# A change to a kernel

A Trainium2 kernel in raw Bass for eight cores. Each change is traced through the code before it is run; then its result is given, and at the end why.

## The inputs

From the reference program:

~~~python
D_MODEL = 1024
BATCH = 8
SEQ = 8192
DEPTH = 1
DEC_BATCH = 32
DEC_SEQ = 2048
PAST_LEN = 128
MIX_WIDTH = D_MODEL
W_A = MIX_WIDTH // 2
W_B = MIX_WIDTH - W_A
HEAD_DIM = 64
N_HEADS_A = W_A // HEAD_DIM
N_HEADS_B = W_B // HEAD_DIM
CONV_A = 3
CONV_B = 31
RMS_EPS = 1e-6
LN_EPS = 1e-5
IN_COLS = 4 * W_A + 3 * W_B
SPLITS = (W_A, 2 * W_A, 3 * W_A, 4 * W_A, 4 * W_A + W_B, 4 * W_A + 2 * W_B)
kernel_name = "hybrid_gated_conv_conformer_encoder"
def setup_inputs(seed: int = 0) -> dict:
    key = jax.random.key(seed)
    ks = jax.random.split(key, 16)
    f32 = jnp.float32
    D = D_MODEL
    x_prompt = jax.random.normal(ks[0], (BATCH, SEQ, D), f32)
    x_sample = jax.random.normal(ks[1], (DEC_BATCH, DEC_SEQ, D), f32)
    c_prompt = jax.random.normal(ks[2], (BATCH, D), f32)
    c_sample = jax.random.normal(ks[3], (DEC_BATCH, D), f32)
    norm_g = 1.0 + 0.02 * jax.random.normal(ks[4], (DEPTH, D), f32)
    w_ada = jax.random.normal(ks[5], (DEPTH, D, 3 * D), f32) * (D ** -0.5)
    b_ada = 0.02 * jax.random.normal(ks[6], (DEPTH, 3 * D), f32)
    w_in = jax.random.normal(ks[7], (DEPTH, D, IN_COLS), f32) * (D ** -0.5)
    conv_a_w = jax.random.normal(ks[8], (DEPTH, CONV_A, W_A), f32) * (CONV_A ** -0.5)
    conv_b_w = jax.random.normal(ks[9], (DEPTH, CONV_B, W_B), f32) * (CONV_B ** -0.5)
    conv_b_b = 0.02 * jax.random.normal(ks[10], (DEPTH, W_B), f32)
    ln_g = 1.0 + 0.02 * jax.random.normal(ks[11], (DEPTH, W_B), f32)
    ln_b = 0.02 * jax.random.normal(ks[12], (DEPTH, W_B), f32)
    w_out = jax.random.normal(ks[13], (DEPTH, MIX_WIDTH, D), f32) * (MIX_WIDTH ** -0.5)
    final_g = 1.0 + 0.02 * jax.random.normal(ks[14], (D,), f32)
    return {"x_prompt": x_prompt, "x_sample": x_sample, "c_prompt": c_prompt, "c_sample": c_sample,
            "norm_g": norm_g, "w_ada": w_ada, "b_ada": b_ada, "w_in": w_in,
            "conv_a_w": conv_a_w, "conv_b_w": conv_b_w, "conv_b_b": conv_b_b,
            "ln_g": ln_g, "ln_b": ln_b, "w_out": w_out, "final_g": final_g}
~~~

## The kernel

This version passes the check below. Parts that the changes do not touch are left out, as marked.

~~~python
import contextlib
import numpy as np
import concourse.bass as bass
import concourse.mybir as mybir
from concourse.bass_utils import run_bass_kernel_spmd
F32 = mybir.dt.float32
BF16 = mybir.dt.bfloat16
AF = mybir.ActivationFunctionType
ALU = mybir.AluOpType
D = 1024
NT = 512
WA_ = 512
INC = 3584
KB = 31
KA = 3
RMS_EPS = 1e-6
LN_EPS = 1e-5
N_CORES = 8
# ... lines 19 to 25 stand in the diff
        self.nc = nc
        self.stack = stack
        self.sems = {}
        self.count = {}
        self.streams = {e: [] for e in self.ENGINES}
        self.waited = {e: {} for e in self.ENGINES}
# ... lines 32 to 36 left out
        self.touch = {}
# ... lines 38 to 73 left out
    def op(self, eng, fn, reads=(), writes=(), signal=True):
        self._touch(reads, writes)
        self._need(eng, self._deps(eng, reads, writes))
        self.pending[eng].append((tuple(reads), tuple(writes)))
        if signal:
            self.count[eng] += 1
            v = self.count[eng]
            sem = self.sems[eng]
            self.streams[eng].append(lambda e, fn=fn, sem=sem: fn(e).then_inc(sem, 1))
            ev = (eng, v)
            for rs, ws in self.pending[eng]:
                for b in rs:
                    self.readers.setdefault(b, []).append(ev)
                for b in ws:
                    self.lastw[b] = ev
                    self.readers[b] = []
            self.pending[eng] = []
        else:
            self.streams[eng].append(lambda e, fn=fn: fn(e))
    def dma(self, eng, fn, reads=(), writes=(), semkey=None):
        self._touch(reads, writes)
        self._sem(semkey)
        self._need(eng, self._deps(eng, reads, writes))
        self.count[semkey] += 16
        v = self.count[semkey]
        sem = self.sems[semkey]
        self.streams[eng].append(lambda e, fn=fn, sem=sem: fn(e).then_inc(sem, 16))
        ev = (semkey, v)
        for b in reads:
            self.readers.setdefault(b, []).append(ev)
        for b in writes:
            self.lastw[b] = ev
            self.readers[b] = []
        return ev
# ... lines 108 to 117 left out
class Ring:
    def __init__(self, name, bufs, tracker):
        self.name, self.bufs, self.t = name, bufs, tracker
        self.pinned = set()
    def next(self, pin=False):
        cands = [j for j in range(len(self.bufs)) if j not in self.pinned]
        j = min(cands, key=lambda j: self.t.touch.get((self.name, j), -1 + 0.001 * j))
        self.t.clock += 1
        self.t.touch[(self.name, j)] = self.t.clock
        if pin:
            self.pinned.add(j)
        return self.bufs[j], (self.name, j)
    def unpin(self, key):
        self.pinned.discard(key[1])
def build_nc(seq_tiles=SEQ_TILES):
# ... lines 133 to 135 left out
    mac_seq, mac_first, mac_last, mac_halo = [], [], [], []
    nb = 0
    for s, n in enumerate(seq_tiles):
        for t in range(n // 2):
            mac_seq.append(s)
            mac_first.append(t == 0)
            mac_last.append(t == n // 2 - 1)
            if t == n // 2 - 1:
                mac_halo.append(None)
            else:
                mac_halo.append(nb)
                nb += 1
    HC = 16 * nb
    nc = bass.Bass("TRN2", target_bir_lowering=False)
    x_d = nc.dram_tensor("x", [ntiles * NT, D], F32, kind="ExternalInput").ap()
    cT_d = nc.dram_tensor("cT", [D, nseq], F32, kind="ExternalInput").ap()
    ng_d = nc.dram_tensor("ngT", [128, 8], F32, kind="ExternalInput").ap()
    wada_d = nc.dram_tensor("w_ada", [D, 3 * D], F32, kind="ExternalInput").ap()
    badaT_d = nc.dram_tensor("b_adaT", [128, 24], F32, kind="ExternalInput").ap()
# ... lines 155 to 161 stand in the diff
    wout_d = nc.dram_tensor("w_out", [D, D], F32, kind="ExternalInput").ap()
    fg_d = nc.dram_tensor("fg", [1, D], F32, kind="ExternalInput").ap()
    y_d = nc.dram_tensor("y", [ntiles * NT, D], F32, kind="ExternalOutput").ap()
    gate_d = nc.dram_tensor("gate_scratch", [nseq, D], F32).ap()
# ... lines 166 to 172 stand in the diff
        def sb(name, shape, dt):
            return st.enter_context(nc.sbuf_tensor(name, shape, dt))
        def ps(name, shape, dt):
            return st.enter_context(nc.psum_tensor(name, shape, dt))
# ... lines 177 to 186 stand in the diff
        ga = sb("ga", [128, 4, PH, 128], BF16)
        gb = sb("gb", [128, 4, PH, 128], BF16)
        XN = Ring("xn", [sb("xn%d" % i, [128, PH, 128], BF16) for i in range(2)], T)
        BR = Ring("br", [sb("br%d" % i, [128, PH, 128], BF16) for i in range(2)], T)
        SQ = Ring("sq", [sb("sq%d" % i, [128, NT], BF16) for i in range(2)], T)
        cbb_bc = sb("cbb_bc", [128, 512], F32)
        mask = sb("mask", [128, 16], F32)
        ident = sb("ident", [128, 128], BF16)
        mhalf = sb("mhalf", [128, 8], F32)
        cT_sb = sb("cT_sb", [128, 8, nseq], F32)
        scT = sb("scT", [128, 8, 32], F32)
        ngT = sb("ngT_sb", [128, 8], F32)
        badaT = sb("badaT_sb", [128, 24], F32)
        caT = sb("caT_sb", [128, 4 * KA], F32)
        lng = sb("lng_sb", [128, 4], F32)
        lnb = sb("lnb_sb", [128, 4], F32)
        gsT = sb("gsT", [128, 8, nseq], F32)
        shT = sb("shT", [128, 8, nseq], F32)
        fg_bc = sb("fg_bc", [128, D], F32)
        gate_bc = sb("gate_bc", [128, D], F32)
        xs = sb("xs", [128, 4, D + 2], BF16)
# ... lines 208 to 214 left out
        TPT = [sb("tp%d" % i, [128, NT + 2], F32) for i in range(5)]
        TP = Ring("tp", [t[:, 0:NT] for t in TPT], T)
        WS = Ring("ws", [sb("ws%d" % i, [128, 256], F32) for i in range(3)], T)
        PB = Ring("pb", [ps("pb%d" % i, [128, NT], F32) for i in range(8)], T)
# ... lines 219 to 224 left out
        def small_load(t, d, key):
            T.dma("sync", lambda e: e.dma_start(out=t[:], in_=d), writes=[key], semkey=("ld", key))
        small_load(cT_sb, cT_d.rearrange("(k p) s -> p k s", p=128), "cT")
        identf, ifkey = TP.next(pin=True)
# ... lines 229 to 231 left out
        for xb in XB.bufs:
            T.op("vector", lambda e, xb=xb: e.memset(xb[:, D:D + 1], float(np.sqrt(RMS_EPS * D))), writes=["xeps"])
        T.op("gpsimd", lambda e: e.memset(mhalf[:], -0.5), writes=["mhalf"])
        T.op("gpsimd", lambda e: e.memset(mask[:], 0.5), writes=["mask"])
        T.op("gpsimd", lambda e: e.affine_select(out=mask[:], in_=mask[:], compare_op=ALU.is_ge, fill=0.0,
# ... lines 237 to 247 stand in the diff
            st_, keys = win_st[n % 3]
            T.dma("sync", lambda e: e.dma_start(out=st_.rearrange("p (k c) -> p k c", k=4),
                                                in_=win_d[kh * 512:(kh + 1) * 512, blk * NT:(blk + 1) * NT].rearrange("(k p) c -> p k c", p=128)),
                  writes=keys, semkey=("wl", n % 3))
        def win_round(n, eng="gpsimd"):
            blk, kh = win_order[n]
            st_, keys = win_st[n % 3]
            T.op(eng, lambda e: e.tensor_copy(out=w_in_sb[:, 4 * kh:4 * kh + 4, blk * NT:(blk + 1) * NT], in_=st_.rearrange("p (k c) -> p k c", k=4)),
                 reads=keys, writes=[("w_in", blk, kh)])
        wo_st = {}
        def wo_load(n):
            kc, c = divmod(n, 4)
            w, wkey = wo_st[n] = WS.next(pin=True)
            T.dma("sync", lambda e: e.dma_start(out=w[:], in_=wout_d[kc * 128:(kc + 1) * 128, c * 256:(c + 1) * 256]),
                  writes=[wkey], semkey=("ws", wkey[1]))
        def wx_load(kc):
            xbuf, xkey = wo_st[kc] = XB.next(pin=True)
            T.dma("sync", lambda e: e.dma_start(out=xbuf[:, 0:D], in_=wout_d[kc * 128:(kc + 1) * 128, :]), writes=[xkey], semkey=("xl", xkey[1]))
# ... lines 266 to 279 left out
        def wg_store(s, n):
            T.dma("sync", lambda e: e.dma_start(out=wg_d[s - 1][:, n * 256:(n + 1) * 256], in_=wob[:, n % 2 * 256:n % 2 * 256 + 256]),
                  reads=[("wob", n % 2), "scT"], writes=[("wg", s, n)], semkey=("wgs", n % 2))
# ... lines 283 to 289 left out
        def wg_load(s, k):
            T.dma("sync", lambda e: e.dma_start(out=w_out_sb[:, 2 * k:2 * k + 2, :].rearrange("p k c -> p (k c)"),
                                                in_=wg_d[s - 1][:, k * 2 * D:(k + 1) * 2 * D]),
                  reads=[("wg", s, n) for n in range(8 * k, 8 * k + 8)], writes=[("w_out", kc, c) for kc in (2 * k, 2 * k + 1) for c in range(4)],
                  semkey=("wgl", k))
        a_bufs = {}
        def a_load(i, subs=range(4), after=()):
            m, q = divmod(i, 2)
            for sub in subs:
                xbuf, xkey = XB.next(pin=True)
                T.dma("sync", lambda e, xbuf=xbuf, r=4 * q + sub: e.dma_start(out=xbuf[:, 0:D], in_=x_v[m, r]),
                      reads=list(after), writes=[xkey], semkey=("xl", xkey[1]))
# ... lines 302 to 322 left out
        def xbar(i, sub):
            hT = hTb[i % 2]
            T.dma("sync", lambda e: e.dma_start_transpose(out=hT[:, :, sub * 128:(sub + 1) * 128], in_=xs[:, sub, 0:D]),
                  reads=[("xs", sub)], writes=[("hTs", i % 2, sub)], semkey=("xt", i % 2, sub))
# ... lines 327 to 345 left out
        def mod_load(kc, third, pin=False, after=()):
            xbuf, xkey = XB.next(pin=pin)
            T.dma("sync", lambda e: e.dma_start(out=xbuf[:, 0:D], in_=wada_d[kc * 128:(kc + 1) * 128, third * D:(third + 1) * D]),
                  reads=list(after), writes=[xkey], semkey=("xl", xkey[1]))
# ... lines 350 to 381 left out
        mbuf, mkey = TP.next(pin=True)
        T.op("vector", lambda e: e.tensor_copy(out=mbuf[:], in_=mbank[:]), reads=[mbkey], writes=[mkey])
        PB.unpin(mbkey)
        mt, mtkey = PB.next()
        for b in range(4):
            T.op("tensor", lambda e, b=b: e.transpose(out=mt[:, b * 128:(b + 1) * 128], in_=mbuf[:, b * 128:(b + 1) * 128], identity=identf),
                 reads=[mkey, ifkey], writes=[mtkey], signal=(b == 3))
        mt5 = mt[:].rearrange("p (b t h c) -> p t h b c", b=4, t=2, h=2)
        for third, dst, dkey in ((1, gsT, "gsT"), (0, shT, "shT")):
            bias = badaT[:, third * 8:third * 8 + 8].rearrange("p (h b) -> p h b", h=2).unsqueeze(3).to_broadcast([128, 2, 4, nseq])
            T.op("vector", lambda e, third=third, dst=dst, bias=bias: e.tensor_tensor(
                out=dst[:].rearrange("p (h b) s -> p h b s", h=2), in0=mt5[:, 1 - third, :, :, 0:nseq], in1=bias, op=ALU.add),
                reads=[mtkey, "badaT"], writes=[dkey])
            if third == 1:
                T.op("vector", lambda e: e.tensor_tensor(out=gsT[:], in0=gsT[:], in1=ngT[:].unsqueeze(2).to_broadcast([128, 8, nseq]), op=ALU.mult),
                     reads=["gsT", "ngT"], writes=["gsT"])
        TP.unpin(mkey)
        TP.unpin(ifkey)
        for kc in range(8):
# ... lines 401 to 407 stand in the diff
            win_load(n + 3)
        a_load(1)
        T.dma("sync", lambda e: e.dma_start(out=wtap, in_=wt_d), writes=gbkeys, semkey=("ld", "wtap"))
        hal = []
        Vkeys = [("t1", j, 1) for j in range(4)] + ["t1h1"]
        def hTh(k):
            return t1[:, k // 2, 1, 0:3, :].rearrange("p r n -> p (r n)")[:, 192 * (k % 2):192 * (k % 2) + HC]
        def halo_load():
            for c0 in range(0, nb, 8):
                xbuf, xkey = XB.next(pin=True)
                nrow = 16 * min(8, nb - c0)
                xn, xnkey = XN.next(pin=True)
                bs = [(m, b) for m, b in enumerate(mac_halo) if b is not None and c0 <= b < c0 + 8]
                for m, b in bs:
                    T.dma("sync", lambda e, xbuf=xbuf, b=b, c0=c0, m=m: e.dma_start(
                        out=xbuf[16 * (b - c0):16 * (b - c0) + 16, 0:D], in_=x_d[(m + 1) * MT:(m + 1) * MT + 16, :]),
                        writes=[(xkey, b)] + ([xkey] if b == c0 else []), semkey=("hl", b))
                hal.append((c0, nrow, xbuf, xkey, xn[:].rearrange("p r c -> p (r c)"), xnkey, [xkey] + [(xkey, b) for m, b in bs]))
        def halo_scale():
            for c0, nrow, xbuf, xkey, xnf, xnkey, keys in hal:
                jb, jkey = TP.next()
                c = a_square(xbuf, keys, TPT[jkey[1]][:].bitcast(BF16)[:, 0:D + 1], jkey, nrow)
                a_scale(xbuf, xkey, xnf, xnkey, c, np_=nrow)
        def halo_turn():
            for k2 in range(8):
                pb, pkey = PB.next()
                pt = pb[:].bitcast(BF16)
                for n, (c0, nrow, xbuf, xkey, xnf, xnkey, keys) in enumerate(hal):
# ... lines 436 to 438 left out
            for c0, nrow, xbuf, xkey, xnf, xnkey, keys in hal:
                XN.unpin(xnkey)
            segs = {}
            for m, b in enumerate(mac_halo):
                if b is not None:
                    lo, hi = segs.get(mac_seq[m], (16 * b, 16 * b))
                    segs[mac_seq[m]] = (min(lo, 16 * b), max(hi, 16 * b + 16))
            hkeys = [("hh", kc) for kc in range(8)]
            for mt_, op in ((gsT, ALU.mult), (shT, ALU.add)):
                for s, (lo, hi) in segs.items():
                    hv = t1[:, :, 1, 0:3, :].rearrange("p j r n -> p j (r n)").rearrange("p j (k c) -> p j k c", k=2)[:, :, :, lo:hi]
# ... lines 450 to 476 stand in the diff
            T.dma("sync", lambda e: e.dma_start(out=w[:], in_=wc_d[h]), reads=[("wcd", h)], writes=[wkey], semkey=("wcl", wkey[1]))
            wc_slot[h] = (w, [wkey], wkey)
        gate_st = {}
        def gate_load(kc, after=()):
            gate_st[kc] = mod_load(kc, 2, pin=True, after=after)
        def gate_piece(kc):
            if kc == 0:
                gate_st["bank"] = PB.next(pin=True)
                gate_st["bias"] = TP.next(pin=True)
                bb, bk = gate_st["bias"]
                for q in range(4):
                    T.dma("sync", lambda e, q=q: e.dma_start(out=bb[32 * q:32 * q + nseq, 0:256], in_=bgate_d[:, q * 256:(q + 1) * 256]),
                          writes=[(bk, q)] + ([bk] if q == 0 else []), semkey=("gb", q))
            bank, bkey = gate_st["bank"]
            xbuf, xkey = gate_st[kc]
            for q in range(4):
                T.op("tensor", lambda e, q=q: e.matmul(
                    bank[32 * q:32 * q + 32, 0:256], lhsT=scT[:, kc, :], rhs=xbuf[:, q * 256:(q + 1) * 256],
                    start=(kc == 0), stop=(kc == 7), tile_position=(0, 32 * q)),
                    reads=["scT", xkey], writes=[bkey], signal=(q == 3))
            XB.unpin(xkey)
            if kc == 7:
                bb, bk = gate_st["bias"]
                for q in range(4):
# ... lines 501 to 503 left out
                    T.dma("sync", lambda e, q=q: e.dma_start(out=gate_d[:, q * 256:(q + 1) * 256], in_=bb[32 * q:32 * q + nseq, 0:256]),
                          reads=[bk, (bk, q)], writes=[("gate_d", q)], semkey=("st_gate", q))
                TP.unpin(bk)
                PB.unpin(bkey)
        def load_gate(s):
            T.dma("sync", lambda e: e.dma_start(out=gate_bc[:], in_=gate_d[s:s + 1, :].partition_broadcast(128)),
                  reads=[("gate_d", q) for q in range(4)], writes=["gate_bc"], semkey="ld_gate")
        def mm1(i, col0, n=NT):
            bank, bkey = PB.next()
            blk = col0 // NT
            if i is None:
                for kc in range(8):
                    T.op("tensor", lambda e, bank=bank, kc=kc: e.matmul(bank[:, 0:n], lhsT=w_in_sb[:, kc, col0:col0 + 128], rhs=hTh(kc),
                                                                        start=(kc == 0), stop=(kc == 7)),
                         reads=[("w_in", blk, kc // 4), ("hh", kc)] + Vkeys, writes=[bkey], signal=(kc == 7))
                return bank, bkey
            hT = hTb[i % 2]
            for kc in range(8):
                T.op("tensor", lambda e, bank=bank, kc=kc: e.matmul(bank[:, 0:n], lhsT=w_in_sb[:, kc, col0:col0 + 128], rhs=hT[:, kc, 0:n],
                                                                    start=(kc == 0), stop=(kc == 7)),
                     reads=[("w_in", blk, kc // 4), ("hT", i % 2, kc)] + ([("hTs", i % 2, sub) for sub in range(4)] if kc == 7 else []),
                     writes=[bkey], signal=(kc == 7))
            tick()
# ... lines 527 to 535 stand in the diff
                 reads=[tkey, bkey], writes=[("t1", j, q)])
        ready = set()
        def gated_rows(grp, m, q, j):
            if m == nmac - 1 and q == 1:
                return hTb[0][:, 4 * grp + j, :], ("hT", 0, 4 * grp + j)
            return (gb if grp else ga)[:, j, 4 * q:4 * q + 4, :].rearrange("p r n -> p (r n)"), ("gb" if grp else "ga", j, q)
        def ga_mul(i, j, t, tkey, bank, bkey):
            q = i % 2
            gv, gkey = gated_rows(0, i // 2, q, j)
            T.op("vector", lambda e: e.tensor_tensor(out=gv, in0=bank[:], in1=t[:], op=ALU.mult), reads=[tkey, bkey], writes=[gkey])
# ... lines 546 to 552 stand in the diff
                ga_mul(i, j, t, tkey, bank, bkey)
        half = {}
        def pair_half(kind, i, j, h):
            ba, bb_, func, scale = KIND[kind]
            bank, bkey = mm1(i, (bb_ if h else ba) * NT + j * 128)
            if h == 0:
                t, tkey = half[kind] = TP.next(pin=True)
                act_to(t, tkey, bank, bkey, func, scale)
            else:
                t, tkey = half.pop(kind)
                second(kind, i, j, t, tkey, bank, bkey)
                TP.unpin(tkey)
        def pair(kind, i, j):
            pair_half(kind, i, j, 0)
            pair_half(kind, i, j, 1)
        def pair_all(kind, i, mid=None):
            ba, bb_, func, scale = KIND[kind]
            held = []
            for j in range(4):
                bank, bkey = mm1(i, ba * NT + j * 128)
                t, tkey = TP.next(pin=True)
# ... lines 574 to 577 left out
            for j in range(4):
                bank, bkey = mm1(i, bb_ * NT + j * 128)
                t, tkey = held[j]
                second(kind, i, j, t, tkey, bank, bkey)
                TP.unpin(tkey)
        def halo_pair(kind, j):
            ba, bb_, func, scale = KIND[kind]
            if True:
                bank, bkey = mm1(None, ba * NT + j * 128, HC)
                t, tkey = TP.next()
                act_to(t, tkey, bank, bkey, func, scale, HC)
                bank2, bkey2 = mm1(None, bb_ * NT + j * 128, HC)
                if kind == "glu":
                    uh, uhkey = halo_u
                    T.op("vector", lambda e, j=j, t=t, bank2=bank2: e.scalar_tensor_tensor(
                        out=uh[:, j * HC:(j + 1) * HC].rearrange("p (s n) -> p n s", s=PH), in0=t[:, 0:HC].rearrange("p (n s) -> p n s", s=PH),
                        scalar=1.0, in1=bank2[:, 0:HC].rearrange("p (n s) -> p n s", s=PH), op0=ALU.add, op1=ALU.mult),
                        reads=[tkey, bkey2], writes=[(uhkey, j)] + ([uhkey] if j == 0 else []))
                    T.dma("sync", lambda e, j=j: e.dma_start(out=uh_d[j * 128:(j + 1) * 128],
                                                             in_=uh[:, j * HC:(j + 1) * HC].rearrange("p (s n) -> p s n", s=PH)),
                          reads=[uhkey, (uhkey, j)], writes=[("uhd", j)], semkey=("uh", j))
                else:
                    T.op("vector", lambda e, j=j, t=t, bank2=bank2: e.tensor_tensor(
                        out=t1H[:, j, :], in0=bank2[:, 0:HC].rearrange("p (b t) -> p b t", t=16)[:, :, 0],
                        in1=t[:, 0:HC].rearrange("p (b t) -> p b t", t=16)[:, :, 0], op=ALU.mult),
# ... lines 603 to 631 stand in the diff
        def tick():
            for st_ in list(lnq):
                if st_[0]() is None:
                    st_.pop(0)
                if not st_:
                    lnq.remove(st_)
        pend = {}
        zdone = set()
        def conv(m, h):
# ... lines 641 to 652 stand in the diff
            ls, lskey = LS.next(pin=True)
            if h % 2 == 0:
                pend["xn"] = []
            xb_ = pend["xn"]
# ... lines 657 to 671 stand in the diff
                T.op("vector", lambda e: e.reduce_sum(out=ls[:, 0, :], in_=o3(), axis=mybir.AxisListType.X), reads=[ob[1]], writes=[lskey])
            def centre():
                T.op("vector", lambda e: e.scalar_tensor_tensor(out=o3(), in0=bc(0), scalar=-1.0 / 64, in1=o3(), op0=ALU.mult, op1=ALU.add),
                     reads=[ob[1], lskey], writes=[ob[1]])
            def square():
                sqb.extend(SQ.next(pin=True))
                T.op("scalar", lambda e: e.activation(out=sqb[0][:], in_=ob[0], func=AF.Square, scale=0.125), reads=[ob[1]], writes=[sqb[1]])
            def var():
                T.op("vector", lambda e: e.reduce_sum(out=ls[:, 2, :], in_=sqb[0][:].rearrange("p (r c) -> p r c", r=PH), axis=mybir.AxisListType.X),
                     reads=[sqb[1], lskey], writes=[lskey])
                SQ.unpin(sqb[1])
            def scale():
                if h % 2 == 0:
                    if spare(XN) < 1:
                        return False
                    xb_.extend(XN.next(pin=True))
                xn, xnkey = xb_
                T.op("gpsimd", lambda e: e.tensor_scalar(out=ls[:, 1, :], in0=ls[:, 2, :], scalar1=LN_EPS, scalar2=0.0, op0=ALU.add, op1=ALU.add),
# ... lines 690 to 697 left out
            if h % 2 == 1:
                got = []
                def turn():
# ... lines 701 to 705 left out
                    T.dma("sync", lambda e: e.dma_start_transpose(out=br[:], in_=xn[:].rearrange("p r c -> p (r c)")),
                          reads=[xnkey, (xnkey, 0), (xnkey, 1)], writes=[brkey], semkey=("yt", brkey[1]))
# ... lines 708 to 738 left out
        def zb(i, j):
            q = i % 2
            bank, bkey = mm1(i, 3072 + j * 128)
# ... lines 742 to 762 left out
        def conv_a(m, q, j, eng="vector"):
# ... lines 764 to 773 left out
            def tap(k):
# ... lines 775 to 788 left out
        def d_load(m, q, sub):
            xbuf, xkey = XB.next(pin=True)
            T.dma("sync", lambda e: e.dma_start(out=xbuf[:, 0:D], in_=x_v[m, 4 * q + sub]), writes=[xkey], semkey=("xl", xkey[1]))
            d_bufs[(m, q, sub)] = (xbuf, xkey)
        fin = []
        def d_group(m, q, n):
            sub, h = divmod(n, 2)
            r = 4 * q + sub
            bank, bkey = PB.next()
# ... lines 798 to 821 left out
        def d_finish():
# ... lines 823 to 828 left out
            else:
                T.op("vector", lambda e: e.scalar_tensor_tensor(out=xbuf[:, 0:D], in0=xbuf[:, 0:D], scalar=rsE[:, c:c + 1], in1=fg_bc[:],
                                                                op0=ALU.mult, op1=ALU.mult),
# ... lines 832 to 834 left out
        def y_store():
            xbuf, xkey, m, r = stq.pop(0)
            T.dma("sync", lambda e: e.dma_start(out=y_v[m, r], in_=xbuf[:, 0:D]),
                  reads=[xkey], writes=[("ydram", xkey[1])], semkey=("xst", xkey[1]))
            XB.unpin(xkey)
        def last_of_seq(m):
            return mac_last[m] and m + 1 < nmac
# ... lines 842 to 845 left out
            if 1 <= n < 5:
                xbuf, xkey, c = a_bufs[n - 1]
                a_scale(xbuf, xkey, xs[:, n - 1, 0:D], ("xs", n - 1), c)
            if 2 <= n < 6 and i > 2:
                xbar(i, n - 2)
        CONV = (14, 17, 20, 23, 25, 27, 29, 31)
        PERIOD_1 = list(range(40, 44)) + list(range(8, 16)) + list(range(24, 36))
        CONV_0 = tuple(PERIOD_1[p] for p in (0, 1, 3, 5, 7, 9, 11, 14))
        LAST = (9, 11, 13, 15, 33, 35, 25, 26)
        def period(i, ev, lo=0):
            m, q = divmod(i, 2)
            pm = m - 1
            for f in ev.get(lo - 1, ()):
                f()
            order = list(range(lo, 36))
            if i == 1:
                order = PERIOD_1
# ... lines 863 to 883 left out
        def events(i):
            m, q = divmod(i, 2)
            pm = m - 1
            nxt = i + 1 if i + 1 < ntiles else None
            last = i == ntiles - 1
            ev = {}
# ... lines 890 to 902 stand in the diff
            if q == 1:
                cg = LAST if last else CONV if i > 1 else CONV_0
                if i > 1:
                    at(5, wc_load, 0)
# ... lines 907 to 914 stand in the diff
                for n in range(8):
                    at(24 + n, h_mod, nxt, n)
            if pm >= 0:
                for sub in range(4):
                    if last:
                        continue
                    at((-1, -1, 9, 11)[sub], d_load, pm, q, sub)
                    at(18 + 2 * sub, d_pow)
                    at(20 + 2 * sub, d_finish)
                    at(22 + 2 * sub, y_store)
                if q == 1 and last_of_seq(pm) and not last:
                    for k in range(4):
                        at(25 + 2 * k, wg_load, mac_seq[m], k)
                if q == 0:
                    for j in range(4):
                        at(2 * j, conv_a, pm, 0, j)
                        at(25 + 2 * j, conv_a, pm, 1, j)
            if last:
                for j in range(4):
                    at(32 + j, conv_a, m, 0, j)
# ... lines 935 to 957 left out
        turn_tile(1)
        for j in range(4):
            pair("glu", 1, j)
            u_store(1, j)
            if j < 3:
# ... lines 963 to 975 stand in the diff
            for j in range(4):
                halo_pair("glu", j)
        if nb:
            halo_back()
        for n in range(3, 6):
            gate_load(n)
        T.dma("sync", lambda e: e.dma_start(out=cbb_bc[:], in_=cbb_d.partition_broadcast(128)), writes=["cbb"], semkey="ld_cbb")
        T.dma("sync", lambda e: e.dma_start(out=fg_bc[:], in_=fg_d.partition_broadcast(128)), writes=["fg_bc"], semkey="ld_fg")
        if nb:
# ... lines 985 to 997 stand in the diff
        P = PERIOD_1
        for h, p, eng in ((5, 3, "vector"), (6, 4, "vector"), (7, 6, "vector")):
            at(P[p], wc_build, h, eng)
        at(P[8], lambda: TP.unpin(wt2[1]))
        for h, p in enumerate((0, 1, 2, 6, 7, 10, 11, 12)):
            at(P[p], wc_store, h)
        if ntiles > 2:
            for sub in range(4):
                at(P[sub], a_load, 2, (sub,))
            for n in range(5):
                at(P[(2, 3, 4, 5, 7)[n]], a_next, 2, n)
            for sub in range(4):
                at(P[8], xbar, 2, 3 - sub)
            for n in range(8):
                at(P[12 + n], h_mod, 2, n)
        for n in range(2, 8):
            at(P[n - 2], gate_piece, n)
        at(P[11], t1_rows1, 0)
        at(P[11], t1_rows0, 0)
        at(P[7], load_gate, 0)
# ... lines 1018 to 1069 left out
def _core_inputs(k, x_prompt, x_sample, c_prompt, c_sample, shared):
    xs4 = x_sample[4 * k:4 * k + 4].reshape(-1, D)
    x = np.concatenate([x_prompt[k], xs4], axis=0)
    cT = np.ascontiguousarray(np.concatenate([c_prompt[k][None], c_sample[4 * k:4 * k + 4]], axis=0).T)
    m = {"x": np.ascontiguousarray(x, dtype=np.float32), "cT": cT.astype(np.float32)}
# ... lines 1075 to 1089 stand in the diff
        "ngT": f(np.asarray(norm_g)[0].reshape(8, 128).T),
        "w_ada": f(np.asarray(w_ada)[0]),
        "b_adaT": f(np.asarray(b_ada)[0].reshape(24, 128).T),
        "b_gate": f(np.asarray(b_ada)[0][2 * D:].reshape(1, D).repeat(5, axis=0)),
        "w_in": f(np.asarray(w_in)[0]),
        "caT": f(np.asarray(conv_a_w)[0].reshape(KA, 4, 128).transpose(2, 1, 0).reshape(128, 4 * KA)),
        "wtap": _wtap(np.asarray(conv_b_w, dtype=np.float32)[0]),
        "cbb": f(np.asarray(conv_b_b)[0].reshape(1, 512)),
        "lngT": f(np.asarray(ln_g)[0].reshape(4, 128).T),
        "lnbT": f(np.asarray(ln_b)[0].reshape(4, 128).T),
        "w_out": f(np.asarray(w_out)[0]),
        "fg": f(np.asarray(final_g).reshape(1, D)),
    }
def kernel(x_prompt, x_sample, c_prompt, c_sample, norm_g, w_ada, b_ada, w_in,
           conv_a_w, conv_b_w, conv_b_b, ln_g, ln_b, w_out, final_g):
    x_prompt = np.asarray(x_prompt, dtype=np.float32)
    x_sample = np.asarray(x_sample, dtype=np.float32)
    c_prompt = np.asarray(c_prompt, dtype=np.float32)
    c_sample = np.asarray(c_sample, dtype=np.float32)
# ... lines 1109 to 1119 left out
~~~

## The check

Each version is built for the chip and then run in the instruction-level simulator with its race detector on. The run must end, and the outputs must be finite and agree with the reference within bounds. A version can fail by a data race, a semaphore race, a deadlock, NaN or inf, wrong values, a read of memory that it has not written, or a refusal by the build. The simulator fills memory that was never written with NaN and refuses most reads of bytes that still belong to an earlier tile.

## Change 1, to the kernel above

~~~diff
--- before.py
+++ after.py
@@ -19,7 +19,9 @@
 SEQ_TILES = (16, 4, 4, 4, 4)
 PH = 8
 MT = 1024
-SH = 5
+SH = 3
+NTP = 8 * SH * PH
+NWC = 8 * NTP
 class Tracker:
     ENGINES = ("tensor", "vector", "scalar", "gpsimd", "sync")
     def __init__(self, nc, stack):
@@ -155,7 +157,7 @@
     bgate_d = nc.dram_tensor("b_gate", [nseq, D], F32, kind="ExternalInput").ap()
     win_d = nc.dram_tensor("w_in", [D, INC], F32, kind="ExternalInput").ap()
     ca_d = nc.dram_tensor("caT", [128, 4 * KA], F32, kind="ExternalInput").ap()
-    wt_d = nc.dram_tensor("wtap", [128, 32 * SH * PH], F32, kind="ExternalInput").ap()
+    wt_d = nc.dram_tensor("wtap", [128, 8 * NTP], F32, kind="ExternalInput").ap()
     cbb_d = nc.dram_tensor("cbb", [1, 512], F32, kind="ExternalInput").ap()
     lng_d = nc.dram_tensor("lngT", [128, 4], F32, kind="ExternalInput").ap()
     lnb_d = nc.dram_tensor("lnbT", [128, 4], F32, kind="ExternalInput").ap()
@@ -166,7 +168,7 @@
     u_d = nc.dram_tensor("u_scratch", [2, 512, PH, 128], BF16).ap()
     uh_d = nc.dram_tensor("uh_scratch", [512, PH, 2 * max(nb, 1)], BF16).ap()
     wg_d = nc.dram_tensor("wg_scratch", [max(nseq - 1, 1), 128, 8 * D], BF16).ap()
-    wc_d = nc.dram_tensor("wc_scratch", [8, 128, 4 * SH * 128], BF16).ap()
+    wc_d = nc.dram_tensor("wc_scratch", [8, 128, NWC], BF16).ap()
     x_v = x_d.rearrange("(m n r) d -> m r n d", n=128, r=PH)
     y_v = y_d.rearrange("(m n r) d -> m r n d", n=128, r=PH)
     with contextlib.ExitStack() as st:
@@ -177,10 +179,11 @@
         T = Tracker(nc, st)
         w_in_sb = sb("w_in_sb", [128, 8, INC], BF16)
         w_out_sb = sb("w_out_sb", [128, 8, D], BF16)
-        WC = Ring("wc", [sb("wc%d" % i, [128, 4 * SH * 128], BF16) for i in range(2)], T)
-        V = sb("V", [128, 32, 132], BF16)
-        VH = sb("VH", [128, 32, 2 * max(nb, 1)], BF16)
-        u_sb = sb("u_sb", [128, 4, NT], BF16)
+        WC = Ring("wc", [sb("wc%d" % i, [128, NWC], BF16) for i in range(2)], T)
+        V = sb("V", [128, 48, 132], BF16)
+        VL = sb("VL", [128, 64, 2], BF16)
+        VH = sb("VH", [128, 64, 2 * max(nb, 1)], BF16)
+        u_sb = sb("u_sb", [128, 2, NT], BF16)
         t1 = sb("t1", [128, 4, 2, 6, 128], BF16)
         t1L = sb("t1L", [128, 4, 1], BF16)
         t1H = sb("t1H", [128, 4, max(nb, 1)], BF16)
@@ -237,11 +240,12 @@
                                                  base=0, pattern=[[-8, 16]], channel_multiplier=1), reads=["mask"], writes=["mask"])
         T.op("gpsimd", lambda e: e.affine_select(out=mask[:], in_=mask[:], compare_op=ALU.is_ge, fill=0.0,
                                                  base=7, pattern=[[8, 16]], channel_multiplier=-1), reads=["mask"], writes=["mask"])
+        T.op("vector", lambda e: e.tensor_tensor(out=mask[:, 0:8], in0=mask[:, 0:8], in1=mask[:, 8:16], op=ALU.add), reads=["mask"], writes=["mask"])
         T.op("vector", lambda e: e.memset(scT[:], 0.0), writes=["scT"])
         T.op("scalar", lambda e: e.activation(out=scT[:, :, 0:nseq], in_=cT_sb[:], func=AF.Silu), reads=["cT", "scT"], writes=["scT"])
         win_order = [(blk, kh) for blk in (5, 4, 0, 2, 3, 1, 6) for kh in range(2)]
         win_st = [(ga[:].rearrange("p j r n -> p (j r n)").bitcast(F32), [("ga", j, q) for j in range(4) for q in range(2)]),
-                  (V[:].rearrange("p g c -> p (g c)")[:, 0:4096].bitcast(F32), [("V", j) for j in range(4)] + ["Vl", "Vr"]),
+                  (V[:].rearrange("p g c -> p (g c)")[:, 0:4096].bitcast(F32), [(k, n) + hf for n in range(3) for k, hf in (("V", (0,)), ("V", (1,)), ("Vl", ()), ("Vr", ()))]),
                   (w_out_sb[:].rearrange("p k c -> p (k c)")[:, 0:4096].bitcast(F32), [("w_out", kc, c) for kc in range(4) for c in range(4)])]
         def win_load(n):
             blk, kh = win_order[n]
@@ -401,7 +405,7 @@
             T.op("vector", lambda e, kc=kc: e.tensor_scalar(out=hTb[0][:, kc, :], in0=hTb[0][:, kc, :], scalar1=gsT[:, kc, 0:1],
                                                             scalar2=shT[:, kc, 0:1], op0=ALU.mult, op1=ALU.add),
                  reads=[("hT", 0, kc), "gsT", "shT"], writes=[("hT", 0, kc)])
-        wtap = gb[:].rearrange("p j r n -> p (j r n)").bitcast(F32)[:, 0:32 * SH * PH]
+        wtap = gb[:].rearrange("p j r n -> p (j r n)").bitcast(F32)[:, 0:8 * NTP]
         gbkeys = [("gb", j, q) for j in range(4) for q in range(2)]
         for n in range(5):
             win_round(n)
@@ -450,27 +454,27 @@
                     T.op("gpsimd", lambda e, mt_=mt_, op=op, s=s, lo=lo, hi=hi, hv=hv: e.tensor_tensor(
                         out=hv, in0=hv, in1=mt_[:, :, s:s + 1].rearrange("p (j k) s -> p j k s", j=4).to_broadcast([128, 4, 2, hi - lo]), op=op),
                         reads=hkeys + ["gsT", "shT"], writes=hkeys + Vkeys)
-        NWC = 4 * SH * 128
         wc_stage = [(w[:], [("wc", n)]) for n, w in enumerate(WC.bufs)]
         wflat = w_out_sb[:].rearrange("p k c -> p (k c)")
-        for n in (2, 0, 1):
+        for n in (3, 4, 2, 0, 1):
             wc_stage.append((wflat[:, n * NWC:(n + 1) * NWC], [("w_out", kc, c) for kc in range(8) for c in range(4)
                                                               if n * NWC < kc * D + c * 256 + 256 and kc * D + c * 256 < (n + 1) * NWC]))
         wc_slot = {}
         wt2 = []
         def taps_keep():
-            wt2.extend(TP.next(pin=True))
-            T.op("vector", lambda e: e.tensor_copy(out=wt2[0][:, 0:480], in_=wtap[:, 800:1280]), reads=gbkeys, writes=[wt2[1]])
+            t, tkey = TP.next(pin=True)
+            wt2.extend((TPT[tkey[1]][:].bitcast(BF16), tkey))
+            T.op("vector", lambda e: e.tensor_copy(out=wt2[0][:, 0:4 * NTP], in_=wtap[:, 4 * NTP:8 * NTP]), reads=gbkeys, writes=[wt2[1]])
         def taps(h):
-            return wtap[:, h * 160:(h + 1) * 160] if h < 5 else wt2[0][:, (h - 5) * 160:(h - 4) * 160]
+            return wtap[:, h * NTP:(h + 1) * NTP] if h < 4 else wt2[0][:, (h - 4) * NTP:(h - 3) * NTP]
         def wc_build(h, eng):
-            w, keys = wc_stage[h] if h < 5 else wc_stage[h - 5]
+            w, keys = wc_stage[h % 7]
             T.op(eng, lambda e: e.tensor_tensor(
-                out=w.rearrange("p (a c) -> p a c", c=16), in0=taps(h).unsqueeze(2).to_broadcast([128, 160, 16]),
-                in1=mask[:].unsqueeze(1).to_broadcast([128, 160, 16]), op=ALU.mult), reads=(gbkeys if h < 5 else [wt2[1]]) + ["mask"], writes=keys)
+                out=w.rearrange("p (a c) -> p a c", c=8), in0=taps(h).unsqueeze(2).to_broadcast([128, NTP, 8]),
+                in1=mask[:, 0:8].unsqueeze(1).to_broadcast([128, NTP, 8]), op=ALU.mult), reads=(gbkeys if h < 4 else [wt2[1]]) + ["mask"], writes=keys)
             wc_slot[h] = (w, keys, None)
         def wc_store(h):
-            w, keys = wc_stage[h] if h < 5 else wc_stage[h - 5]
+            w, keys = wc_stage[h % 7]
             T.dma("sync", lambda e: e.dma_start(out=wc_d[h], in_=w), reads=keys, writes=[("wcd", h)], semkey=("wcs", h))
         def wc_load(h):
             w, wkey = WC.next(pin=True)
@@ -527,9 +531,14 @@
             return bank, bkey
         def act_to(t, tkey, bank, bkey, func, scale=1.0, n=NT):
             T.op("scalar", lambda e: e.activation(out=t[:, 0:n], in_=bank[:, 0:n], func=func, scale=scale), reads=[bkey], writes=[tkey])
-        def u_mul(j, t, tkey, bank, bkey):
-            T.op("vector", lambda e: e.scalar_tensor_tensor(out=u_sb[:, j, :], in0=t[:], scalar=1.0, in1=bank[:], op0=ALU.add, op1=ALU.mult),
-                 reads=[tkey, bkey], writes=[("u", j)])
+        def u_buf(i, j):
+            if i < 2 and j >= 2:
+                return SQ.bufs[j - 2][:], ("sq", j - 2)
+            return u_sb[:, j % 2, :], ("u", j % 2)
+        def u_mul(i, j, t, tkey, bank, bkey):
+            u, ukey = u_buf(i, j)
+            T.op("vector", lambda e: e.scalar_tensor_tensor(out=u, in0=t[:], scalar=1.0, in1=bank[:], op0=ALU.add, op1=ALU.mult),
+                 reads=[tkey, bkey], writes=[ukey])
         def t1_mul(i, j, t, tkey, bank, bkey):
             q = i % 2
             T.op("vector", lambda e: e.tensor_tensor(out=t1[:, j, q, 1:5, :].rearrange("p r n -> p (r n)"), in0=bank[:], in1=t[:], op=ALU.mult),
@@ -546,7 +555,7 @@
         KIND = {"glu": (5, 4, AF.Tanh, 0.5), "a1": (0, 2, AF.Copy, 1.0), "a2": (3, 1, AF.Silu, 1.0)}
         def second(kind, i, j, t, tkey, bank, bkey):
             if kind == "glu":
-                u_mul(j, t, tkey, bank, bkey)
+                u_mul(i, j, t, tkey, bank, bkey)
             elif kind == "a1":
                 t1_mul(i, j, t, tkey, bank, bkey)
             else:
@@ -603,29 +612,48 @@
                         reads=[tkey, bkey2], writes=["t1H"])
         def halo_back():
             for j in range(4):
-                T.dma("sync", lambda e, j=j: e.dma_start(out=VH[:, 8 * j:8 * j + 8, :],
-                                                         in_=uh_d[j * 128:(j + 1) * 128].rearrange("(g c) s n -> (c s) g n", c=16)),
+                T.dma("sync", lambda e, j=j: e.dma_start(out=VH[0:64, 16 * j:16 * j + 16, :],
+                                                         in_=uh_d[j * 128:(j + 1) * 128].rearrange("(g c) s n -> (c s) g n", c=8)),
                       reads=[("uhd", j)], writes=[("VH", j)], semkey=("vh", j))
+        def halo_copy():
+            T.dma("sync", lambda e: e.dma_start(out=VH[64:128], in_=VH[0:64]), reads=[("VH", j) for j in range(4)], writes=["VH1"], semkey="vh1")
         def u_store(i, j):
             m, q = divmod(i, 2)
+            u, ukey = u_buf(i, j)
             T.dma("sync", lambda e: e.dma_start(out=u_d[m % 2, j * 128:(j + 1) * 128, 4 * q:4 * q + 4, :],
-                                                in_=u_sb[:, j, :].rearrange("p (s n) -> p s n", s=4)),
-                  reads=[("u", j)], writes=[("ud", m % 2, q, j)], semkey=("us", q, j))
-        def v_left(m):
+                                                in_=u.rearrange("p (s n) -> p s n", s=4)),
+                  reads=[ukey], writes=[("ud", m % 2, q, j)], semkey=("us", q, j))
+        def vs(m, j):
+            n = (4 * m + j) % 3
+            return n, V[:, 16 * n:16 * n + 16, :]
+        def v_left(m, j):
+            n, v = vs(m, j)
             if mac_first[m]:
-                T.op("gpsimd", lambda e: e.memset(V[:, :, 0:2], 0.0), writes=["Vl"])
+                T.op("gpsimd", lambda e: e.memset(v[:, :, 0:2], 0.0), writes=[("Vl", n)])
             else:
-                T.op("gpsimd", lambda e: e.tensor_copy(out=V[:, :, 0:2], in_=V[:, :, 128:130]), reads=[("V", j) for j in range(4)], writes=["Vl"])
-        def v_right(m):
+                T.op("gpsimd", lambda e: e.tensor_copy(out=v[:, :, 0:2], in_=VL[:, 16 * j:16 * j + 16, :]), reads=[("VL", j)], writes=[("Vl", n)])
+        def v_right(m, j):
+            n, v = vs(m, j)
             b = mac_halo[m]
-            if b is None:
-                T.op("gpsimd", lambda e: e.memset(V[:, :, 130:132], 0.0), writes=["Vr"])
-            else:
-                T.op("gpsimd", lambda e: e.tensor_copy(out=V[:, :, 130:132], in_=VH[:, :, 2 * b:2 * b + 2]), reads=[("VH", j) for j in range(4)], writes=["Vr"])
+            for hf in range(2):
+                p, c = slice(64 * hf, 64 * hf + 64), slice(130 - hf, 132 - hf)
+                if b is None:
+                    T.op("vector", lambda e, p=p, c=c: e.memset(v[p, :, c], 0.0), writes=[("Vr", n)])
+                else:
+                    T.op("vector", lambda e, p=p, c=c: e.tensor_copy(out=v[p, :, c], in_=VH[p, 16 * j:16 * j + 16, 2 * b:2 * b + 2]),
+                         reads=["VH1" if hf else ("VH", j)], writes=[("Vr", n)])
         def v_load(m, j):
-            T.dma("sync", lambda e: e.dma_start(out=V[:, 8 * j:8 * j + 8, 2:130],
-                                                in_=u_d[m % 2, j * 128:(j + 1) * 128].rearrange("(g c) s n -> (c s) g n", c=16)),
-                  reads=[("ud", m % 2, 0, j), ("ud", m % 2, 1, j)], writes=[("V", j)], semkey=("vl", j))
+            n, v = vs(m, j)
+            for hf in range(2):
+                T.dma("sync", lambda e, hf=hf: e.dma_start(out=v[64 * hf:64 * hf + 64, :, 2 - hf:130 - hf],
+                                                           in_=u_d[m % 2, j * 128:(j + 1) * 128].rearrange("(g c) s n -> (c s) g n", c=8)),
+                      reads=[("ud", m % 2, 0, j), ("ud", m % 2, 1, j), ("Vl", n)], writes=[("V", n, hf)],
+                      semkey=("vl", n, hf))
+        def v_keep(m, j):
+            if not mac_last[m]:
+                n, v = vs(m, j)
+                T.op("gpsimd", lambda e: e.tensor_copy(out=VL[:, 16 * j:16 * j + 16, :], in_=v[:, :, 128:130]),
+                     reads=[("V", n, 0), ("V", n, 1), ("Vr", n)], writes=[("VL", j)])
         lnq = []
         def spare(ring):
             return len(ring.bufs) - len(ring.pinned)
@@ -641,12 +669,13 @@
             j = h // 2
             bank, bkey = PB.next(pin=True)
             w, wkeys, wkey = wc_slot.pop(h)
-            for g in range(4):
-                for k in range(SH):
-                    T.op("tensor", lambda e, g=g, k=k: e.matmul(
-                        bank[:, g * 128:(g + 1) * 128], lhsT=V[:, 4 * h + g, k:k + 128], rhs=w[:, (g * SH + k) * 128:(g * SH + k + 1) * 128],
+            n, v = vs(m, j)
+            for g in range(8):
+                for k, off in enumerate((0, 2, 3)):
+                    T.op("tensor", lambda e, g=g, k=k, off=off: e.matmul(
+                        bank[:, g * 64:(g + 1) * 64], lhsT=v[:, 8 * (h % 2) + g, off:off + 128], rhs=w[:, (g * SH + k) * 64:(g * SH + k + 1) * 64],
                         start=(k == 0), stop=(k == SH - 1)),
-                        reads=wkeys + [("V", j), "Vl", "Vr"], writes=[bkey], signal=(g == 3 and k == SH - 1))
+                        reads=wkeys + [("V", n, 0), ("V", n, 1), ("Vl", n), ("Vr", n)], writes=[bkey], signal=(g == 7 and k == SH - 1))
             if wkey is not None:
                 WC.unpin(wkey)
             ob = []
@@ -657,15 +686,15 @@
             sqb = []
             def o3():
                 return ob[0].rearrange("p (r c) -> p r c", r=PH)
-            cb = cbb_bc[:, h * 64:(h + 1) * 64].rearrange("p (g c) -> p g c", g=4).unsqueeze(1).to_broadcast([128, PH, 4, 16])
+            cb = cbb_bc[:, h * 64:(h + 1) * 64].rearrange("p (g c) -> p g c", g=8).unsqueeze(1).to_broadcast([128, PH, 8, 8])
             def bc(k):
                 return ls[:, k, :].unsqueeze(2).to_broadcast([128, PH, 64])
             def evac():
                 if spare(TP) < 2:
                     return False
                 ob.extend(TP.next(pin=True))
-                o4 = ob[0].rearrange("p (r g c) -> p r g c", r=PH, g=4)
-                T.op("vector", lambda e: e.tensor_tensor(out=o4, in0=bank[:].rearrange("p (g r c) -> p r g c", g=4, r=PH), in1=cb, op=ALU.add),
+                o4 = ob[0].rearrange("p (r g c) -> p r g c", r=PH, g=8)
+                T.op("vector", lambda e: e.tensor_tensor(out=o4, in0=bank[:].rearrange("p (g r c) -> p r g c", g=8, r=PH), in1=cb, op=ALU.add),
                      reads=[bkey, "cbb"], writes=[ob[1]])
                 PB.unpin(bkey)
             def mean():
@@ -890,13 +919,14 @@
             def at(g, f, *a):
                 ev.setdefault(g, []).append(lambda: f(*a))
             if q == 1 and i > 1:
-                at(-1, v_left, m)
-                at(-1, v_right, m)
+                for j in range(3):
+                    at(-1, v_left, m, j)
+                    at(-1, v_right, m, j)
                 at(-1, t1_rows1, m)
             for j in range(4):
                 if i > 1:
                     at(2 * j + 1, u_store, i, j)
-                    if q == 1:
+                    if q == 1 and j < 3:
                         at(2 * j + 5, v_load, m, j)
             if q == 1 and i > 1:
                 at(15, t1_rows0, m)
@@ -907,8 +937,14 @@
                     at(5, wc_load, 1)
                 for n, g in enumerate(cg):
                     at(g, conv, m, n)
+                    if n % 2 == 0:
+                        at(g, v_keep, m, n // 2)
                     if n + 2 < 8 and i > 1:
                         at(g, wc_load, n + 2)
+                    if n == 1:
+                        at(g, v_left, m, 3)
+                        at(g, v_right, m, 3)
+                        at(g, v_load, m, 3)
             if nxt is not None and i > 1:
                 for n in range(6):
                     at(1 + 2 * n, a_next, nxt, n)
@@ -963,13 +999,14 @@
                 wc_build(j, "vector")
         if nb:
             halo_turn()
-        for j in range(4):
-            v_load(0, j)
+        for j in range(3):
+            v_left(0, j)
+        for n in range(3):
+            gate_load(n)
+        v_load(0, 0)
         taps_keep()
         wc_build(3, "vector")
         wc_build(4, "vector")
-        for n in range(3):
-            gate_load(n)
         for j in range(3):
             pair("a2", 0, j)
         if nb:
@@ -985,13 +1022,17 @@
             for j in range(4):
                 halo_pair("a1", j)
         gate_piece(0)
+        if nb:
+            halo_copy()
         gate_load(6)
+        v_load(0, 1)
         BR.unpin(halo_u[1])
-        v_left(0)
-        v_right(0)
+        for j in range(3):
+            v_right(0, j)
         pair("a2", 0, 3)
         gate_piece(1)
         gate_load(7)
+        v_load(0, 2)
         ev = events(1)
         def at(g, f, *a):
             ev.setdefault(g, []).insert(0, lambda: f(*a))
@@ -1075,15 +1116,16 @@
     m.update(shared)
     return m
 def _wtap(w):
-    out = np.zeros((16, PH, 32, SH, PH), np.float32)
-    wg = w.reshape(KB, 32, 16)
-    for s in range(PH):
-        for m in range(SH):
-            for r in range(PH):
-                tap = PH * (m - 2) + s - r + 15
-                if 0 <= tap < KB:
-                    out[:, s, :, m, r] = wg[tap].T
-    return np.ascontiguousarray(out.reshape(128, 32 * SH * PH))
+    out = np.zeros((2, 8, PH, 64, SH, PH), np.float32)
+    wg = w.reshape(KB, 64, 8)
+    for hf, shifts in enumerate(((0, 2, None), (1, 3, 4))):
+        for m, k in enumerate(shifts):
+            for s in range(PH):
+                for r in range(PH):
+                    tap = -1 if k is None else PH * (k - 2) + s - r + 15
+                    if 0 <= tap < KB:
+                        out[hf, :, s, :, m, r] = wg[tap].T
+    return np.ascontiguousarray(out.reshape(128, 8 * NTP))
 def _shared(norm_g, w_ada, b_ada, w_in, conv_a_w, conv_b_w, conv_b_b, ln_g, ln_b, w_out, final_g):
     f = lambda a: np.ascontiguousarray(np.asarray(a, dtype=np.float32))
     return {
~~~

### Trace

1. The hunks in order.
- `SH = 3`, `NTP` = 192, `NWC` = 1536.
- `wt_d` has 1536 columns; `wc_d` is [8,128,1536].
- `WC` slots are 1536 wide, `V` is [128,48,132], `VL` is new, `VH` is [128,64,2nb], `u_sb` has 2 slots.
- `mask[:, 0:8]` += `mask[:, 8:16]`.
- `win_st[1]` takes the per-slot V keys.
- `wtap` is 1536 fp32 of `gb`.
- `wc_stage` has 7 entries; `taps_keep` copies to bf16; `wc_build` and `wc_store` use `h % 7`.
- `u_buf` puts j = 2, 3 of tiles 0 and 1 in `SQ.bufs`.
- `halo_back` fills 64 partitions; `halo_copy`, `vs` and `v_keep` are new; `v_left`, `v_right`, `v_load` work per j.
- `conv` runs 8 groups × 3 matmuls at offsets 0, 2, 3; `evac` uses g = 8.
- `events` and the prologue move the V calls.
- `_wtap` gets a new layout.

2. Space, bytes per partition. WC goes 10240 to 6144 (−4096). V goes 8448 to 12672 (+4224). VL adds 256. nb = 7+1+1+1+1 = 11, so VH goes 1408 to 2816 (+1408). `u_sb` goes 4096 to 2048 (−2048). The net is −256. `wtap` needs 6144 bytes of the 8192 in `gb`; `taps_keep` writes 768 bf16 into a row of 1028. Everything fits.

3. Are the taps right? Partition is (hf, c, s), 2×8×8. Half 0 loads columns 2:130, so column x holds block x−2. Half 1 loads 1:129, so column x holds block x−1. For output row n, offsets 0, 2, 3 read blocks n−2, n, n+1 in half 0 and n−1, n+1, n+2 in half 1. `_wtap` gives half 0 shifts (0, 2, None), meaning blocks n−2, n and zero weight; half 1 gets (1, 3, 4), meaning n−1, n+1, n+2. All five shifts occur once. Columns are (group, m, r), so head h takes groups 8h to 8h+7, matching `v[:, 8 * (h % 2) + g, ...]` with j = h // 2.

4. The mask. The two selects keep 0.5 where 8·col ≤ p ≤ 8·col+7, so col = p // 8. After the add, column c is set for p // 8 = c or c+8, the channel in both halves. The `rhs` block (g·3+k)·64 holds (r, c), and `evac` reads "(g r c)" with 8·8·8 = 512 columns.

5. Edge columns. The matmuls read columns 0 to 130. Half 0: `v_left` writes 0:2, the load 2:130, `v_right` 130:132. Half 1: column 0 by `v_left` (read at zero weight), 1:129 by the load, 129:131 by `v_right`. All read columns are written and finite. Half 1 column 1 is written by both `v_left` and the load; `v_load` lists `("Vl", n)` in its reads, so the DMA follows the copy, and the next `v_left` on that slot follows that DMA as a reader. `v_keep` saves columns 128:130: blocks 126, 127 in half 0; in half 1 block 127 and a halo block. Half 1 offset 0, row 0 would need block −1 at column... with column x holding block x−1, offset 0 at row n reads column n, block n−1.

6. That last fact corrects step 5 and tests step 3. Half 1 offset 0 carries shift 1, a real weight, so column 0 must hold block −1, the previous macro's block 127. `VL` position 0 holds old column 128, which in half 1 is block 127. `v_left` puts it in column 0, and column 1 is overwritten by the load with block 0. Correct. For `mac_first` the memset gives 0. Offsets 2 and 3 read columns n+2, n+3, blocks n+1, n+2; row 127 reads 129 and 130, the two halo blocks. Step 3 stands.

7. Slot rotation, n = (4m+j) % 3. m = 0: 0,1,2,0; m = 1: 1,2,0,1; last m = 15: 0,1,2,0. j = 3 always reuses the slot of j = 0. It is traced at `if n == 1` after `conv(m, 1)`, and `v_keep(m, 0)` stands at n = 0. The writes of Vl, Vr and V keys follow those readers. The prologue's `at` inserts at position 0, which does not reorder these entries. `v_left(m, j)` reads `VL` j at position −1 (j < 3) or after conv 1 (j = 3), before `v_keep(m, j)` at conv 2j rewrites it. `VL` is written in every macro that has a successor in its sequence.

8. Prologue `v_left(0, j)` moved earlier. V is also `win_st[1]`, whose keys include `("Vl", n)`. `win_load(n + 3)` is printed for n up to 4; the later loads (n = 10, 13 use V) and rounds (n = 7, 10, 13 use V) are in lines left out. Tile 1's glu needs only blocks 5 and 4, so their place relative to `v_left` is not shown. The passing code issued all four `v_load(0, j)` at this point, which wrote the staging bytes, so a staging pair could not be open across it in trace order. Later loads would erase V data; none can follow. The keys order the memset behind the last round.

9. Staging. Entries: h0 wc0, h1 wc1, h2 → n=3 (4608:6144), h3 → n=4 (6144:7680), h4 → n=2, h5 → n=0, h6 → n=1, h7 → wc0. All end below 8192. Does `wc_build(7)` at P[6] overwrite wc0 too early? `wc_store(0)` is at P[0] and `conv(0, 0)` at CONV_0[0] = P[0], both earlier. Convs 2 to 7 run at P[3,5,7,9,11,14]; builds 5, 6, 7 at P[3,4,6] precede theirs. Stores at P[6,7,10,11,12] follow their builds. `wt2` is unpinned at P[8], after build 7. `wc_build(4)` follows `taps_keep` and reads `wt2[1]`. For m = 0 `wc_slot` holds all eight; entry 7 is set after entry 0 is popped.

10. u buffers. For i > 1, `u_store(i, j)` is at 2j+1 and `u_mul` of j+2 comes two pairs later, so key `("u", j % 2)` orders the rewrite behind the store. Tile 1 stores after each pair. Tile 0's order is left out; `u_buf` gives it four distinct buffers, and `("sq", j - 2)` equals the ring's key.

11. `halo_copy` reads `VH[0:64]` under the four `("VH", j)` keys after `halo_back`, and writes `VH1` before `v_right`. It is an SBUF to SBUF DMA with partitions in dim 0. `v_right` starts at partition 0 or 64 with one input on the same partitions. Two Vector writes share `("Vr", n)` on disjoint partitions. The half 1 output starts at element 129 in bf16; the Trainium skill, SBUF — State Buffer, requires only element alignment.

12. PSUM. Eight groups share a bank, each with `start=(k == 0)`. The Trainium skill, PSUM — Partial Sum Buffer, says such a matmul clears bits and not data; each group finishes its three matmuls before the next starts, so sums survive.

13. Semaphores. `("vl", j)` had 4, `("vl", n, hf)` has 6, and `vh1` adds one: 3 more. The total depends on left-out lines. Each reuse of a `vl` key writes `("V", n, hf)` and follows the readers of the previous load, so one DMA is in flight per semaphore. The load's pattern `(c s) g n` merges c (stride 1024) with s (stride 128, count 8) evenly.

14. No fault follows from the printed lines. The riskiest new access is half 1 column 1, written by `v_left` and by the load, closed by `("Vl", n)` in the reads of `v_load`. Remaining doubt lies in `_deps`, the semaphore total and the unseen prologue. The forecast is a pass.

Verdict before the run: it passes the check (chance of passing: 66 in 100).

### Result

The version failed with a data race.

~~~text
RaceCondition: Single-core race (core 0)
WRITE(V) without proper synchronization with prior op WRITE(V) that updates sm58 to 16, but this WRITE only waited on sm58 >= 0. The prior op is SDMA packets on HWDGE queue of SP (qSPDynamicHW) engines 0,1,2,3,4,5,6,7,8,9,10,11,12,13,14,15 (#89 on engine 0).
The two writes touch different bytes of one aligned 4-byte SBUF block, which the hardware read-modify-writes as a unit.
Prior Instruction I-27153 :  SP DMACopy out=[dt.bfloat16@V_set+407617:[[6336, 64], [132, 16], [1, 128]]] in=[dt.bfloat16@u_scratch_set+131072:[[128, 64], [8192, 16], [1, 128]]] queue=qSPDynamicHW mode=Copy oob_is_err=True cce_op=AluOpType.bypass single_packet=False ant_dge_precooked=False  update:S[sm58]+=16
Current Instruction I-16008 : DVE TensorCopy out=[dt.bfloat16@V_set+407745:[[6336, 64], [132, 16], [1, 2]]] in=[dt.bfloat16@VH_set+90464:[[1408, 64], [22, 16], [1, 2]]]  update:S[sm2]++1
~~~

## Trying a fix

The prior write is the half 1 DMA of `v_load(0, 1)`: 407617 = 64·6336 + 16·132 + 1, so slot 1, column 1, and source offset 131072 = 128·1024 is j = 1. The current write, 407745, starts 128 elements later, at column 129: `v_right(0, 1)`, half 1. The change's `2 - hf:130 - hf` ends the load at column 128, and columns 128 and 129 share one 4-byte block. The load names `("Vl", n)` and `("V", n, hf)`, the edge write only `("Vr", n)`, so neither waits. The reverse order occurs too: `v_load(0, 2)` and every `v_load(m, 3)` are traced after their `v_right`. Element alignment (step 11) does not order shared blocks. A repair must order both directions; `("Vr", n)` in the load's reads does, through last writer and reader list. Column 1 already has `("Vl", n)`.

~~~diff
--- before.py
+++ after.py
@@ -648,5 +648,5 @@
                 T.dma("sync", lambda e, hf=hf: e.dma_start(out=v[64 * hf:64 * hf + 64, :, 2 - hf:130 - hf],
                                                            in_=u_d[m % 2, j * 128:(j + 1) * 128].rearrange("(g c) s n -> (c s) g n", c=8)),
-                      reads=[("ud", m % 2, 0, j), ("ud", m % 2, 1, j), ("Vl", n)], writes=[("V", n, hf)],
+                      reads=[("ud", m % 2, 0, j), ("ud", m % 2, 1, j), ("Vl", n), ("Vr", n)], writes=[("V", n, hf)],
                       semkey=("vl", n, hf))
         def v_keep(m, j):
~~~

The Vector edge write now waits for both loads of its slot when they are traced first, and a load waits for the edge write when that comes first. All waits point backwards in trace order, so no cycle arises, and no semaphore or byte is added. Half 0 gains an unneeded but harmless wait. The first race may have hidden another fault in the new staging, the SQ buffers or left-out lines; that is the main doubt. Chance of passing: 82 in 100.

The patched version passed the check.

The run confirms that adding `("Vr", n)` to the reads of `v_load` clears the check; the version was not run on a chip. It cures the fault; half 0, whose boundary is column 130, gets order it does not need. That the added read key makes the load wait for the edge write, and a later edge write wait for the load, rests on `_deps` and `_need`, whose lines are left out; the run agrees with it. No run tested the two directions separately. "the edge write only `("Vr", n)`" is false: `reads=["VH1" if hf else ("VH", j)]` stands there too. For i > 1 the loads of j = 0 to 2 also follow their `v_right`.

## Why change 1 failed

Two writes to different bytes of one aligned 4-byte SBUF block need an order when one is a DMA and the other an engine's. The message gives that rule: the hardware read-modify-writes such a block as a unit. Before the change both partition halves split at column 130, byte 260 of a 264-byte group row and a word boundary, so load and edge copy shared no word and needed no common key.

The alignment rule cited in step 11 covers legality, not concurrent neighbouring writes. The Trainium skill, DMA: Bandwidth & Descriptors, says transfers below 512 B are read-modify-write, and these runs are 256 B; the 4-byte unit is the message's. Harm on a chip is plausible and not run.

The trace in hindsight. Step 11 stood on the faulty write and closed it on the wrong question: "The half 1 output starts at element 129 in bf16; ... requires only element alignment." That shows the operand is legal. It does not show the write is ordered against its neighbour. Step 5 had listed "1:129 by the load, 129:131 by `v_right`" and checked ordering only for column 1, where `v_left` and the load overlap. Its remark that half 1 column 0 is read at zero weight was also false, and step 6 corrected it.

The byte offset 129·2 = 258 and the key lists were both in print. Step 14's "No fault follows from the printed lines" was therefore false, and it named the wrong riskiest access. The space, slot and staging numbers recount correctly; step 8's "none can follow" rested on the passing code and was not shown. The trace named no second fault, and the patched version, which changes one reads list, showed none in the check.

To carry over. When a change moves the boundary between two writers of an SBUF row of elements narrower than 4 bytes, convert it to bytes and check whether the two ranges share an aligned 4-byte word; in a bf16 row that starts on a word, an odd column does. If they do, the race detector requires a wait between a DMA issued by `sync` and another engine's write there, so their dependency keys must meet, or another chain of waits must order them, whichever of the two is traced first.
